# A change to a kernel

A Trainium2 kernel in raw Bass. Each change is traced through the code before it is run; then its result is given, and at the end why.

## The inputs

From the reference program:

~~~python
D_MODEL = 1024
BATCH = 1
SEQ = 512
DEPTH = 1
DEC_BATCH = 8
DEC_SEQ = 4
PAST_LEN = 256
PAGE_SIZE = 128
HEAD_DIM = 64
N_HEADS_FOX = 8
N_HEADS_DIL = 8
W_FOX = N_HEADS_FOX * HEAD_DIM
W_DIL = N_HEADS_DIL * HEAD_DIM
D_MIX = W_FOX + W_DIL
N_IN = 3 * W_FOX + 3 * W_DIL + N_HEADS_FOX
DIL_CONFIGS = ((128, 1), (512, 4), (2048, 16))
MAX_WINDOW = 2048
Q_BLOCK = 128
N_BUCKETS = 32
MAX_DISTANCE = 2048
N_KEYS = 128
N_EXPERTS = N_KEYS * N_KEYS
PEER_HEADS = 8
PEER_TOPK = 16
D_QUERY = 256
PEER_BLOCK = 256
RMS_EPS = 1e-6
FORGET_BIAS_INIT = 3.0
kernel_name = "hymba_fox_dilated_peer_step"
_drawn_inputs = setup_inputs
def setup_inputs(seed: int = 0) -> dict:
    key = jax.random.key(seed)
    ks = jax.random.split(key, 24)
    f32 = jnp.float32
    n_pages = PAST_LEN // PAGE_SIZE
    n_used = DEC_BATCH * n_pages
    n_pool = n_used + max(1, n_used // 4)
    win_buf = min(MAX_WINDOW, PAST_LEN)
    def nrm(k, shape, scale):
        return jax.random.normal(k, shape, f32) * scale
    return {
        "x_prompt": nrm(ks[0], (BATCH, SEQ, D_MODEL), 1.0),
        "x_sample": nrm(ks[1], (DEC_BATCH, DEC_SEQ, D_MODEL), 1.0),
        "cache_k_fox": nrm(ks[2], (DEPTH, n_pool, PAGE_SIZE, N_HEADS_FOX, HEAD_DIM), 1.0),
        "cache_v_fox": nrm(ks[3], (DEPTH, n_pool, PAGE_SIZE, N_HEADS_FOX, HEAD_DIM), 1.0),
        "cache_logf_fox": jax.nn.log_sigmoid(FORGET_BIAS_INIT + nrm(ks[4], (DEPTH, n_pool, PAGE_SIZE, N_HEADS_FOX), 1.0)),
        "cache_k_win": nrm(ks[5], (DEPTH, DEC_BATCH, win_buf, N_HEADS_DIL, HEAD_DIM), 1.0),
        "cache_v_win": nrm(ks[6], (DEPTH, DEC_BATCH, win_buf, N_HEADS_DIL, HEAD_DIM), 1.0),
        "page_table": jax.random.permutation(ks[7], n_pool)[:n_used].reshape(DEC_BATCH, n_pages).astype(jnp.int32),
        "g_attn": 1.0 + nrm(ks[8], (DEPTH, D_MODEL), 0.02),
        "w_in": nrm(ks[9], (DEPTH, D_MODEL, N_IN), D_MODEL ** -0.5),
        "b_fgate": FORGET_BIAS_INIT + nrm(ks[10], (DEPTH, N_HEADS_FOX), 0.1),
        "g_out_fox": 1.0 + nrm(ks[11], (DEPTH, W_FOX), 0.02),
        "g_out_dil": 1.0 + nrm(ks[12], (DEPTH, W_DIL), 0.02),
        "w_out": nrm(ks[13], (DEPTH, D_MIX, D_MODEL), D_MIX ** -0.5),
        "rel_bias": nrm(ks[14], (N_BUCKETS, N_HEADS_DIL), 0.5),
        "g_ffn": 1.0 + nrm(ks[15], (DEPTH, D_MODEL), 0.02),
        "w_query": nrm(ks[16], (DEPTH, D_MODEL, PEER_HEADS * D_QUERY), D_MODEL ** -0.5),
        "sub_keys": nrm(ks[17], (DEPTH, 2, N_KEYS, D_QUERY // 2), (D_QUERY // 2) ** -0.5),
        "u_experts": nrm(ks[18], (DEPTH, N_EXPERTS, D_MODEL), D_MODEL ** -0.5),
        "v_experts": nrm(ks[19], (DEPTH, N_EXPERTS, D_MODEL), (PEER_HEADS * PEER_TOPK) ** -0.5),
        "g_final": 1.0 + nrm(ks[20], (D_MODEL,), 0.02),
    }
def setup_inputs(seed=0):
    import zlib
    import numpy as np
    out = dict(_drawn_inputs(seed))
    spreads = {}
    factors = {'g_out_fox': 16.925, 'g_out_dil': 17.678, 'g_ffn': 30.288, 'g_final': 8.715}
    for name, (base, spread) in spreads.items():
        noise = np.random.default_rng([zlib.crc32(name.encode()), seed]).standard_normal(out[name].shape)
        drawn = base * np.exp(spread * noise) if base else spread * noise
        out[name] = jnp.asarray(drawn.astype(out[name].dtype))
    for name, factor in factors.items():
        out[name] = (out[name] * factor).astype(out[name].dtype)
    return out
~~~

## The kernel

This version passes the check below. Parts that the changes do not touch are left out, as marked.

~~~python
import math
import numpy as np
import concourse.bass as bass
from concourse import mybir
from contextlib import ExitStack
F32 = mybir.dt.float32
F32R = mybir.dt.float32r
U32 = mybir.dt.uint32
BF16 = mybir.dt.bfloat16
ACT = mybir.ActivationFunctionType
ALU = mybir.AluOpType
AX = mybir.AxisListType
P = 128
D = 1024
KD = D // P
SEQ, DEC_B, DEC_S, PAST = 512, 8, 4, 256
PAGE = 128
NS = DEC_B * DEC_S
NT = SEQ + NS
TT = SEQ // P + 1
NTP = TT * P
HALF = NT // 2
HD, NH = 64, 8
# ... lines 24 to 30 left out
SCALE8 = HD ** 0.5
# ... lines 32 to 35 left out
GT = 4
# ... lines 37 to 39 left out
SR = NSLOT // SG
# ... lines 41 to 43 left out
def build(nc, A, O):
# ... lines 45 to 48 left out
    def sb(stack, name, shape, dt=F32, side="left"):
        return stack.enter_context(nc.sbuf_tensor(name, shape, dt, side=side))
    def ps(stack, name, shape):
        return stack.enter_context(nc.psum_tensor(name, shape, F32))
# ... lines 53 to 58 left out
    with ctx:
# ... lines 60 to 65 left out
        mid_hi = sb(persistent, "mid_hi", [P, KD, NT], F32R)
        mid_lo = sb(persistent, "mid_lo", [P, KD, NT], F32R)
# ... lines 68 to 75 left out
        def late_sem(name):
            late_sems.append(nc.alloc_semaphore(name=name))
            return late_sems[-1]
# ... lines 79 to 81 left out
        def pipelined_norm(sems, source, row_of, slot_tiles, gain, stat, root, rtmp, sq, tp, hi, lo):
# ... lines 83 to 121 left out
            def half_split_lo(dve, n):
# ... lines 123 to 125 left out
                nc.vector.tensor_tensor(lo[:, k0:k0 + 4, t * P:t * P + r], tp[n % 3][:, :, :r],
                                        hi[:, k0:k0 + 4, t * P:t * P + r].bitcast(F32), ALU.subtract).then_inc(split_lo, 1)
# ... lines 128 to 168 left out
        def mm3(out, a_hi, a_lo, b_hi, b_lo, first, last):
            nc.tensor.matmul(out, a_hi, b_hi, start=first, stop=False)
            nc.tensor.matmul(out, a_hi, b_lo, start=False, stop=False)
            return nc.tensor.matmul(out, a_lo, b_hi, start=False, stop=last)
        def token_rows_product(st, tag, xhi, xlo, w, wld, w_dram, widths, evacuate, acc):
# ... lines 174 to 181 left out
            def on_scalar(act, chunks=range(w_tiles)):
                for chunk in chunks:
# ... lines 184 to 187 left out
                    nc.scalar.activation(whi[:, u, :, :n], w[:, u, :, :n], ACT.Copy).then_inc(hi_done, 1)
            def split_lo(dve, chunk):
                dve.wait_ge(hi_done, chunk + 1)
                u, n = chunk % 2, widths[chunk]
                nc.vector.tensor_tensor(wlo[:, u, :, :n], w[:, u, :, :n], whi[:, u, :, :n].bitcast(F32),
                                        ALU.subtract).then_inc(lo_done, 1)
# ... lines 194 to 229 left out
        with ExitStack() as st:
            x_in = sb(st, "x_in", [P, TT, D])
            gain = sb(st, "a_gain", [P, D])
# ... lines 233 to 245 left out
            def _(sp):
# ... lines 247 to 250 left out
                sp.dma_start(gain[:], A["g_attn_row"].broadcast_to([P, D])).then_inc(gain_ld, 16)
# ... lines 252 to 268 left out
            norm = pipelined_norm(n_sems, source, row_of, (0, 1), gain, stat, root, rtmp, sq, tp, xhi, xlo)
            @block.scalar
            def _(act):
# ... lines 272 to 274 left out
                def between(n):
# ... lines 276 to 278 left out
                    if n == 7:
                        act.wait_ge(t_mm, 2)
                        nc.scalar.activation(brow[:, :SEQ], bp[:, :SEQ], ACT.Copy, scale=SCALE8).then_inc(t_ev, 1)
                        nc.scalar.activation(brow[:, SEQ:], bp[:, SEQ:], ACT.Copy, scale=SCALE8).then_inc(t_ev, 1)
# ... lines 283 to 310 left out
        with ExitStack() as st:
# ... lines 312 to 332 left out
            def project_on_scalar(act):
                act.sem_inc(ev_done, 2)
                def split(m, u):
                    act.wait_ge(wld[u], 16 * m + 16)
                    act.wait_ge(mm_done, 2 * m + u + 1)
                    nc.scalar.activation(whi[:, u], w[:, u], ACT.Copy).then_inc(hi_done, 1)
                def turn(m, last):
                    split(m, 1)
                    act.wait_ge(mm_done, 2 * m + 3)
                    nc.scalar.activation(qkT[:, 2 * m, :].rearrange("p (a b) -> p a b", a=2),
                                         zp[0][:, :, :HALF], ACT.Copy).then_inc(ev_done, 1)
# ... lines 344 to 351 left out
                    nc.scalar.activation(kz[:].rearrange("p (a b) -> p a b", a=2),
                                         zp[1][:, :, :HALF], ACT.Copy).then_inc(ev_done, 1)
# ... lines 354 to 369 left out
            def project_on_vector(dve):
# ... lines 371 to 373 left out
                def split(m, u):
                    dve.wait_ge(hi_done, 2 * m + u + 1)
                    nc.vector.tensor_tensor(wlo[:, u], w[:, u], whi[:, u].bitcast(F32), ALU.subtract).then_inc(lo_done, 1)
# ... lines 377 to 386 left out
                for k in range(0, KD, 2):
                    pair = slice(k, k + 2)
                    nc.vector.tensor_tensor(wlo[:, 0, pair], w[:, 0, pair], whi[:, 0, pair].bitcast(F32),
                                            ALU.subtract).then_inc(first_split, 1)
                dve.wait_ge(first_split, KD // 2)
# ... lines 392 to 428 left out
        with ExitStack() as st:
# ... lines 430 to 439 left out
            def values_on_scalar(act):
# ... lines 441 to 443 left out
                nc.scalar.activation(ge[:], ga[:], ACT.Exp, scale=-1.0).then_inc(f_act, 1)
# ... lines 445 to 499 left out
        UC = PAST + NS
# ... lines 501 to 508 left out
        T = sb(paged, "T", [P, 4, UC])
# ... lines 510 to 526 left out
        with ExitStack() as st:
# ... lines 528 to 544 left out
            S = [ps(st, f"S{i}", [P, SEQ]) for i in range(4)]
# ... lines 546 to 559 left out
            def attend_on_gpsimd(pool):
# ... lines 561 to 563 left out
                nc.gpsimd.memset(T[:], NEG).then_inc(sam["clear"], 1)
# ... lines 565 to 577 left out
                for g in range(DEC_B // GB):
                    for bi in range(GB):
                        rws = slice(NS * bi, NS * (bi + 1))
                        past = bass.AP(bias_dram.tensor, NH * DIST + SEQ - 1 - PAST, [[DIST, NH], [-1, DEC_S], [1, PAST]])
                        pool.dma_start(T[rws, 2 + g, :PAST], past).then_inc(sam["dil"], 16)
                        new = bass.AP(bias_dram.tensor, NH * DIST + SEQ - 1, [[DIST, NH], [-1, DEC_S], [1, DEC_S]])
                        c0 = PAST + DEC_S * (GB * g + bi)
                        pool.dma_start(T[rws, 2 + g, c0:c0 + DEC_S], new).then_inc(sam["dil"], 16)
# ... lines 586 to 618 left out
            def attend_on_tensor(pe):
                pe.wait_ge(const_ev, 1)
                def scores(s):
# ... lines 622 to 633 left out
                    if j < FOX:
                        for u in range(2):
                            nc.tensor.matmul(S[s % 2 * 2 + u][:, max(i - 1, 0) * P:n], identr[:], causalr[:, 0 if i else P:],
                                             start=False, stop=True, skip_group_check=True).then_inc(s_mm, 1)
                def turn(s):
# ... lines 639 to 647 left out
                    for u in range(2):
                        for k in range(s % QB + 1):
                            cols = slice(k * P, (k + 1) * P)
                            last = nc.tensor.transpose(TE[u][:, cols], E[:, s % RE, u, cols], ident[:])
# ... lines 652 to 682 left out
            def attend_on_vector(dve):
                nc.vector.memset(ones[:], 1.0).then_inc(ones_set, 1)
                def maxima(s):
                    j, i = s // QB, s % QB
                    n = (i + 1) * P
                    for u in range(2):
# ... lines 689 to 694 left out
                        nc.vector.tensor_tensor_reduce(
                            out=E[:, s % RE, u, :n], in0=S[s % 2 * 2 + u][:, :n], in1=bias, scale=-1.0 / SCALE8, scalar=3.0e38,
# ... lines 697 to 705 left out
                def split_lo(j):
                    dve.wait_ge(o_hi, j + 1)
                    nc.vector.scalar_tensor_tensor(mid_lo[:, j, :SEQ], OT[j % 2][:], gO[:, j:j + 1], mid_hi[:, j, :SEQ].bitcast(F32),
                                                   ALU.mult, ALU.subtract).then_inc(o_lo, 1)
# ... lines 710 to 727 left out
            def attend_on_scalar(act):
                act.wait_ge(const_ld, 16)
                nc.scalar.activation(causalr[:], causal[:], ACT.Copy)
                nc.scalar.activation(identr[:], ident[:], ACT.Copy).then_inc(const_ev, 1)
                def exponentials(s):
                    n = (s % QB + 1) * P
                    for u in range(2):
                        act.wait_ge(max_done, 2 * s + u + 1)
                        nc.scalar.activation(E[:, s % RE, u, :n], E[:, s % RE, u, :n], ACT.Exp, bias=negm[:, s, u:u + 1], scale=-1.0,
                                             accum_out=den[:, s, u:u + 1]).then_inc(e_done, 1)
                def split_hi(j):
# ... lines 739 to 745 left out
                    nc.scalar.activation(mid_hi[:, j, :SEQ], OT[j % 2][:], ACT.Copy, scale=gO[:, j:j + 1]).then_inc(o_hi, 1)
                exponentials(0)
                exponentials(1)
                for s in range(STEPS):
                    for u in range(2):
                        if kept_by_scalar(s, u):
                            out, acc = keep_turned(act, s, u)
                            nc.scalar.activation(out, acc, ACT.Copy).then_inc(kept_a, 1)
# ... lines 754 to 782 left out
                attend_on_vector(dve)
        vw = sb(persistent, "vw", [P, GT, D], side="right")
# ... lines 785 to 790 stand in the diff
            o_s = sb(st, "o_s", [NS, D])
            sq_s = sb(st, "sq_s", [NS, 512])
            full_s = sb(st, "full_s", [P, KD, NS])
            hmask = sb(st, "hmask", [P, NH])
            sel = sb(st, "sel", [P, 2, NS])
            L = sb(st, "sL", [P, 2, UC])
            E = sb(st, "sE", [P, 2, UC])
            ET = sb(st, "sET", [P, 2, NPG + 1, P])
            negm = sb(st, "snegm", [P, 4])
# ... lines 800 to 806 stand in the diff
            s = sam
            stats = TP[1][:, NPG, 0:2 * (TT - 1)]
# ... lines 809 to 817 left out
            def _(sp):
                for u in range(2):
                    sp.dma_start(w_out[:, u], A["w_out"][u]).then_inc(w_out_loaded[u], 16)
# ... lines 821 to 829 left out
            def _(dve):
# ... lines 831 to 842 left out
                for g in range(2):
                    dve.wait_ge(s["scan"], g + 1)
                    nc.vector.tensor_scalar(T[:, g, :PAST], lg[:, g, :PAST], -SCALE8, None, ALU.mult).then_inc(s["T"], 1)
                    for bi in range(GB):
                        rws = slice(NS * bi, NS * (bi + 1))
                        c0 = PAST + DEC_S * (GB * g + bi)
                        nc.vector.scalar_tensor_tensor(T[rws, g, c0:c0 + DEC_S], lg[rws, g, PAST:], -SCALE8, newmask[rws],
                                                       ALU.mult, ALU.add).then_inc(s["T"], 1)
                def logits(i):
                    if i == 0:
                        dve.wait_ge(s["T"], 2 * (GB + 1))
                    if i >= 2:
# ... lines 855 to 861 stand in the diff
                    if i + 1 < 4:
                        logits(i + 1)
                    dve.wait_ge(s["t_mm"], i + 1)
                    if i >= 2:
                        dve.wait_ge(s["pv"], i - 1)
# ... lines 867 to 872 stand in the diff
                        dve.wait_ge(s["os"], i - 1)
                    nc.vector.scalar_tensor_tensor(
# ... lines 875 to 877 left out
                nc.vector.tensor_tensor(full_s[:], turned_o, gO[:].unsqueeze(2).broadcast_to([P, KD, NS]), ALU.mult).then_inc(s["turn"], 1)
                dve.wait_ge(s["turn"], 3)
                nc.vector.tensor_tensor(mid_lo[:, :, SEQ:], full_s[:], mid_hi[:, :, SEQ:].bitcast(F32), ALU.subtract)
            @block.scalar
            def _(act):
                for i in range(4):
                    act.wait_ge(s["l"], i + 1)
                    if i >= 2:
# ... lines 886 to 891 stand in the diff
                act.wait_ge(s["stat"], 3)
                for kind in range(2):
# ... lines 894 to 898 left out
                nc.scalar.activation(mid_hi[:, :, SEQ:], full_s[:], ACT.Copy).then_inc(s["turn"], 1)
            @block.tensor
            def _(pe):
                def scores(i):
# ... lines 903 to 907 left out
                    for c in range(4):
                        nc.tensor.matmul(S[i % 2][:, PAST:], qd[kind][:, c, GB * g:GB * (g + 1), :],
                                         qkT[:, 2 * (kind * 4 + c) + 1, SEQ:], start=c == 0, stop=c == 3)
                    pe.wait_ge((kld, kwin)[kind][g], 16 * GB * (NPG, 1)[kind])
                    for c in range(4):
                        for bi in range(GB):
                            b = GB * g + bi
                            last = nc.tensor.matmul(S[i % 2][NS * bi:NS * (bi + 1), :PAST], qd[kind][:, c, b, :], kc[:, b, c, :],
                                                    start=c == 0, stop=c == 3)
                    last.then_inc(s["s_mm"], 1)
                def select(i):
# ... lines 919 to 924 stand in the diff
                                                start=True, stop=True)
                last.then_inc(s["stat"], 1)
                scores(0)
                for i, (kind, g) in enumerate(units):
# ... lines 929 to 933 left out
                    if i >= 2:
                        pe.wait_ge(s["et"], i - 1)
# ... lines 936 to 941 stand in the diff
                    nc.tensor.matmul(OP[i % 2][:], ET[:, i % 2, NPG], v[:, TT - 1, kind * 512:(kind + 1) * 512],
                                     start=True, stop=False, skip_group_check=True)
# ... lines 944 to 954 left out
                for kind in range(2):
                    pe.wait_ge(s["oev"], kind + 1)
# ... lines 957 to 962 stand in the diff
        nc.all_engine_barrier()
        h = sb(persistent, "h", [P, TT, D], side="right")
        tables = ExitStack()
# ... lines 966 to 975 left out
        query = ExitStack()
        x2hi, x2lo = mid_hi, mid_lo
        UR = 4
        uw = sb(query, "uw", [P, UR, KD, P])
        uhi = sb(query, "uhi", [P, 2, KD, P], F32R)
        ulo = sb(query, "ulo", [P, 2, KD, P], F32R)
        ge = sb(query, "gelu_out", [P, 2, TD])
        iota = sb(query, "iota", [P, P])
        pick = ExitStack()
# ... lines 985 to 988 left out
        early = ExitStack()
        w_q = sb(early, "qw", [P, 2, KD, P])
# ... lines 991 to 993 left out
        q_hi = sb(early, "qwhi", [P, 2, KD, P], F32R)
        q_lo = sb(early, "qwlo", [P, 2, KD, P], F32R)
# ... lines 996 to 1008 stand in the diff
            out_lo = sb(st, "po_wlo", [P, 2, KD, CW], F32R)
            partial = sb(st, "po_partial", [P, 2, CW])
            mroot, mtmp = (sb(st, "m_" + n, [P, TT, 2]) for n in ("root", "tmp"))
            stat, part_sum, root2, rtmp2 = (sb(st, "f_" + n, [P, TT]) for n in ("stat", "part", "root", "rtmp"))
            sq2 = sb(st, "f_sq", [P, BEFORE])
# ... lines 1014 to 1020 stand in the diff
            SCALES = ("dve", "act", "dve", "act", "pool")
        def group_of(t):
            return next(g for g, (a, b) in enumerate(NORM_GROUPS) if t < b)
        def x2_row(t):
            return x2r[:, 0] if t == 0 else x2r[:NS, 1] if t == TT - 1 else scaled[:, t - 1]
        def half_of(n):
            t, k0 = n // 2, n % 2 * 4
            return slice(k0, k0 + 4), slice(t * P, t * P + rows(t)), rows(t)
        def out_on_sync(sp):
            sp.dma_start(h[:, 0:TT - 1, :], A["x_prompt"].rearrange("(t p) d -> p t d", p=P)).then_inc(h_loaded, 16)
# ... lines 1031 to 1037 stand in the diff
            sp.dma_start(keys[:], A["sub_keys"]).then_inc(keys_loaded, 16)
            for r in range(UR):
                sp.dma_start(uw[:, r], A["u_experts"][r]).then_inc(u_load[r], 16)
        def out_on_scalar(act):
# ... lines 1042 to 1054 stand in the diff
            split(2)
            split(3)
            for u in range(2):
                act.wait_ge(w_q_loaded[u], 16)
                nc.scalar.activation(q_hi[:, u], w_q[:, u], ACT.Copy).then_inc(po["q_split"], 1)
            for i in range(2):
                act.wait_ge(u_load[i], 16)
                nc.scalar.activation(uhi[:, i], uw[:, i], ACT.Copy).then_inc(u_hi, 1)
            def front_squares(t):
                r = rows(t)
                act.wait_ge(po["out"], FINAL - TT + t + 1)
# ... lines 1066 to 1070 left out
            def last_squares(t):
                r = rows(t)
                act.wait_ge(po["out"], FINAL + t + 1)
# ... lines 1074 to 1076 left out
                nc.scalar.activation(sq2[:r, :CW], h[:r, t, BEFORE:], ACT.Square, accum_out=stat[:r, t:t + 1]).then_inc(fs["squared"], 1)
# ... lines 1078 to 1081 left out
            def split_hi(n):
                k, cols, r = half_of(n)
                act.wait_ge(fs["turned"], n + 1)
                nc.scalar.activation(x2hi[:, k, cols], tp2[n % 3][:, :, :r], ACT.Copy).then_inc(fs["split_hi"], 1)
            def row(t):
                act.wait_ge(fs["inverted"], group_of(t) + 1)
                act.wait_ge(fs["gained"], FINAL + t + 1)
                nc.scalar.activation(x2_row(t), x2_row(t), ACT.Copy, scale=stat[:, t:t + 1]).then_inc(scaled_by["act"], 1)
# ... lines 1090 to 1109 left out
        def out_on_gpsimd(pool):
            def gained(chunk, t):
                r = rows(t)
                cols = slice(chunk * CW, (chunk + 1) * CW)
                pool.wait_ge(po["out"], chunk * TT + t + 1)
                nc.gpsimd.tensor_tensor(x2_row(t)[:r, cols], h[:r, t, cols], gain2[:r, cols], ALU.mult).then_inc(fs["gained"], 1)
            pool.sem_inc(u_lo, 2)
            pool.wait_ge(po["gain"], 16)
            for chunk in range(CHUNKS - 1):
                for t in range(TT):
                    gained(chunk, t)
                    if chunk == CHUNKS - 2 and 1 <= t <= 2:
                        pool.wait_ge(u_hi, t)
                        nc.gpsimd.tensor_tensor(ulo[:, t - 1], uw[:, t - 1], uhi[:, t - 1].bitcast(F32), ALU.subtract).then_inc(u_lo, 1)
            for t in range(TT):
                gained(CHUNKS - 1, t)
            t = TT - 1
            pool.wait_ge(fs["inverted"], group_of(t) + 1)
            pool.wait_ge(fs["gained"], FINAL + t + 1)
# ... lines 1129 to 1135 stand in the diff
                r = rows(t)
                cols = slice(chunk * CW, (chunk + 1) * CW)
                n = chunk * TT + t
                dve.wait_ge(po["mm"], n + 1)
                nc.vector.scalar_tensor_tensor(partial[:r, n % 2], out_acc[t][:r, 0], mstat[:r, t, 0:1], h[:r, t, cols],
                                               ALU.mult, ALU.add).then_inc(po["half"], 1)
                dve.wait_ge(po["half"], n + 1)
                nc.vector.scalar_tensor_tensor(h[:r, t, cols], out_acc[t][:r, 1], mstat[:r, t, 1:2], partial[:r, n % 2],
                                               ALU.mult, ALU.add).then_inc(po["out"], 1)
# ... lines 1145 to 1153 left out
            def split_lo(n):
                k, cols, r = half_of(n)
                dve.wait_ge(fs["split_hi"], n + 1)
                nc.vector.tensor_tensor(x2lo[:, k, cols], tp2[n % 3][:, :, :r], x2hi[:, k, cols].bitcast(F32), ALU.subtract).then_inc(fs["split_lo"], 1)
# ... lines 1158 to 1167 stand in the diff
            dve.wait_ge(po["m_inv"], 1)
            dve.wait_ge(h_loaded, 32)
            for chunk in range(CHUNKS - 1):
                for t in range(TT):
# ... lines 1172 to 1174 left out
                    if chunk == CHUNKS - 2 and t >= TT - 2:
                        u = t - (TT - 2)
                        dve.wait_ge(po["q_split"], u + 1)
                        nc.vector.tensor_tensor(q_lo[:, u], w_q[:, u], q_hi[:, u].bitcast(F32), ALU.subtract).then_inc(q_rest, 1)
# ... lines 1179 to 1201 left out
            for n in range(6, 2 * TT):
                split_lo(n)
# ... lines 1204 to 1219 stand in the diff
                pe.wait_ge(scaled_by[SCALES[t]], SCALES[:t + 1].count(SCALES[t]))
                for n in (2 * t, 2 * t + 1):
# ... lines 1222 to 1224 left out
                    for k in range(4):
                        d = (n % 2 * 4 + k) * P
# ... lines 1227 to 1233 stand in the diff
            for t in range(1, TT - 1):
                turn(t)
            return lambda: turn(TT - 1)
        hidden = ExitStack()
        hp = [ps(hidden, f"hp{i}", [P, SEQ]) for i in range(2)]
# ... lines 1239 to 1242 left out
        def u_split_hi(act, m, i, r):
            act.wait_ge(u_load[r], (m - r) * (16 // UR) + 16)
            act.wait_ge(h_mm, m + 1)
            nc.scalar.activation(uhi[:, i], uw[:, r], ACT.Copy).then_inc(u_hi, 1)
        def u_split_lo(pool, m, i, r):
            pool.wait_ge(u_hi, m + 1)
            nc.gpsimd.tensor_tensor(ulo[:, i], uw[:, r], uhi[:, i].bitcast(F32), ALU.subtract).then_inc(u_lo, 1)
        def hidden_product(pe, m, i, parts=(0, 1)):
# ... lines 1251 to 1253 left out
            for k in range(parts[0] * KD // 2, (parts[-1] + 1) * KD // 2):
                last = mm3(hp[i][:, :TD], uhi[:, i, k], ulo[:, i, k], x2hi[:, k, P:SEQ], x2lo[:, k, P:SEQ],
                           k == 0, k == KD - 1)
# ... lines 1257 to 1279 left out
        far = ExitStack()
# ... lines 1281 to 1290 left out
        names = ("tr", "trev", "cut", "oh", "dist", "first", "mm", "ev", "x2p", "tab", "dot", "act")
# ... lines 1292 to 1316 left out
        def multiply(dve, to, b, out):
            nc.vector.tensor_tensor_reduce(out=buffers[to], in0=buffers[to], in1=x2p[:, b // SG], scale=1.0, scalar=0.0,
                                           op0=ALU.mult, op1=ALU.add, accum_out=out).then_inc(gs["dot"], 1)
        with ExitStack() as st:
# ... lines 1321 to 1342 left out
            with ExitStack() as scores:
                zp = ps(scores, "qzp", [P, 2, SEQ])
                sp_ = ps(scores, "qsp", [P, 8, NK])
            gate = ExitStack()
            gp = [ps(gate, f"ggp{i}", [P, 4, P]) for i in range(2)]
            x2p = ps(gate, "x2p", [P, 2, D])
            turned_slots = [gp[i % 2][:].rearrange("p a n -> p (a n)")[:, :TD] for i in range(3)]
            wld = w_q_loaded
            names = ("hi", "lo", "mm", "ev", "smm", "sev", "read", "topk", "exin", "ex", "sum", "chain", "clr")
# ... lines 1352 to 1357 stand in the diff
                for g in range(1, SG):
                    sp.dma_start(x2r[NS * g:NS * (g + 1), 1], x2r[:NS, 1]).then_inc(x2r_spread, 16)
                sp.dma_start(slot_sum[:], A["slot_sum"]).then_inc(x2r_spread, 16)
                with sp.Fori(0, NH - 1) as j:
                    for u in range(2):
                        sp.wait_ge(qs["lo"], 2 * j + u + 3)
# ... lines 1364 to 1369 left out
                for g in range(SG):
                    cols = slice(g * SR, (g + 1) * SR)
                    sp.dma_start(spread_idx[NS * g:NS * (g + 1), :, 0], sample_idx[:, cols]).then_inc(table_spread, 16)
# ... lines 1373 to 1375 left out
                for g in range(SG):
                    cols = slice(g * SR, (g + 1) * SR)
                    sp.dma_start(spread_gate[NS * g:NS * (g + 1), :, 0], GG[:NS, TT - 1, cols]).then_inc(table_spread, 16)
                for e in range(MIX + UR + 2, QX + UR):
                    u_fetch(sp, RT * NH + e, e % UR)
            def route_on_gpsimd(pool):
                pool.sem_inc(qs["lo"], 4)
                def split(n, u):
                    pool.wait_ge(qs["hi"], n + 1)
                    nc.gpsimd.tensor_tensor(wlo[:, u], w[:, u], whi[:, u].bitcast(F32), ALU.subtract).then_inc(qs["lo"], 1)
# ... lines 1386 to 1402 left out
            def route_on_scalar(act):
# ... lines 1404 to 1408 left out
                def split(n, u, j):
                    act.wait_ge(wld[u], 16 * j + 16)
                    act.wait_ge(qs["mm"], n + 1)
                    nc.scalar.activation(whi[:, u], w[:, u], ACT.Copy).then_inc(qs["hi"], 1)
                def turn(j, last):
                    for u in range(2):
                        n = 2 * j + u
                        act.wait_ge(qs["mm"], n + 3)
                        act.wait_ge(qs["smm"], n + 1)
                        nc.scalar.activation(qT[:, u].rearrange("p (a b) -> p a b", a=2), zp[:, :, :HALF],
                                             ACT.Copy).then_inc(qs["ev"], 1)
# ... lines 1420 to 1423 left out
                        nc.scalar.activation(sc[:, u, 0:TT - 1], sp_[:, 0:TT - 1], ACT.Copy)
                        nc.scalar.activation(sc[:NS, u, TT - 1], sp_[:NS, TT - 1], ACT.Copy).then_inc(qs["sev"], 1)
# ... lines 1426 to 1430 left out
                act.sem_inc(qs["hi"], 2)
# ... lines 1432 to 1434 left out
                for e in range(QX):
                    def slots(i):
                        act.wait_ge(gs["tr"], i + 1)
                        nc.scalar.activation(slotT[:, i], turned_slots[i], ACT.Copy).then_inc(gs["trev"], 1)
# ... lines 1439 to 1444 left out
                    if e < 2:
                        act.wait_ge(qs["sev"], 2 * NH + 1)
                        act.wait_ge(x2r_spread, 16 * SG)
                        nc.scalar.activation(x2p[:, e], x2r[:, e], ACT.Copy).then_inc(gs["x2p"], 1)
# ... lines 1449 to 1452 left out
            def route_on_tensor(pe, last_turn):
                pe.sem_inc(qs["mm"], 2)
                pe.sem_inc(qs["smm"], 2)
                pe.sem_inc(h_mm, 2)
                def query_half(u, f):
                    for k in range(KD):
                        last = mm3(zp[:, f, :HALF], whi[:, u, k], wlo[:, u, k],
                                   x2hi[:, k, f * HALF:(f + 1) * HALF], x2lo[:, k, f * HALF:(f + 1) * HALF],
                                   k == 0, k == KD - 1)
                    return last
                def query(n, u):
                    pe.wait_ge(qs["lo"], n + 3)
                    pe.wait_ge(qs["ev"], n + 1)
                    for k in range(KD):
                        for f in range(2):
                            last = mm3(zp[:, f, :HALF], whi[:, u, k], wlo[:, u, k],
                                       x2hi[:, k, f * HALF:(f + 1) * HALF], x2lo[:, k, f * HALF:(f + 1) * HALF],
                                       k == 0, k == KD - 1)
                    last.then_inc(qs["mm"], 1)
# ... lines 1472 to 1481 left out
                pe.wait_ge(po["out"], FINAL + TT - 1)
# ... lines 1483 to 1489 left out
                query_half(0, 1).then_inc(qs["mm"], 1)
# ... lines 1491 to 1519 left out
            def route_on_vector(dve):
                nc.vector.memset(sc[:], 0.0).then_inc(qs["clr"], 1)
                dve.sem_inc(qs["read"], 1)
# ... lines 1523 to 1543 left out
                    dve.sem_inc(qs["read"], 1)
# ... lines 1545 to 1596 left out
                nc.vector.tensor_tensor(heads, heads, first[:].unsqueeze(2).broadcast_to([P, TT * NH, TOPK]),
                                        ALU.subtract).then_inc(qs["exin"], 1)
# ... lines 1599 to 1629 left out
        MID, FREED, SEAM, UNUSED = 17024, 63552, 99904, 162112
# ... lines 1631 to 1639 left out
        more_v = [nc.alloc_sbuf_tensor_at(f"more_v{i}", [P, D], F32,
                                          offset=(MID, FREED)[i // 2] + after_gates + i % 2 * D * 4) for i in range(GT)]
# ... lines 1642 to 1695 left out
        def round_v(act, m):
            source, landed, count = v_place(m)
            act.wait_ge(landed, count)
            nc.scalar.activation(vhi[:, m % GT], source, ACT.Copy).then_inc(xs["vhi"], 1)
        def rest_of_v(dve, m):
            dve.wait_ge(xs["vhi"], m + 1)
            nc.vector.tensor_tensor(vlo[:, m % GT], v_place(m)[0], vhi[:, m % GT].bitcast(F32), ALU.subtract).then_inc(xs["vlo"], 1)
        def round_a(act, m):
            where, _, i, _ = gates_of(m)
            act.wait_ge(xs["a"], m + 1)
            nc.scalar.activation(ahi[:, m % GT], gates[where][0][:, i], ACT.Copy).then_inc(xs["ahi"], 1)
        def rest_of_a(dve, m):
            where, _, i, _ = gates_of(m)
            dve.wait_ge(xs["ahi"], m + 1)
            nc.vector.tensor_tensor(alo[:, m % GT], gates[where][0][:, i], ahi[:, m % GT].bitcast(F32), ALU.subtract).then_inc(xs["alo"], 1)
# ... lines 1711 to 1730 left out
        def gate_on_tensor(pe):
            pe.sem_inc(gs["mm"], RING)
            def turn(pair, half, last):
                j = 2 * pair + half
                def group(i):
# ... lines 1736 to 1741 left out
                    last.then_inc(gs["mm"], 1)
# ... lines 1743 to 1746 left out
        def gate_on_gpsimd(pool):
# ... lines 1748 to 1776 left out
            pool.wait_ge(gs["mm"], NI * N2 + RING)
# ... lines 1778 to 1780 left out
        def gate_on_vector(dve):
            dve.sem_inc(gs["ev"], 2)
            def build_one_hots(j, i):
# ... lines 1784 to 1786 left out
                dve.wait_ge(gs["mm"], j * N2 + i + 1)
# ... lines 1788 to 1797 left out
            def split_lo(m, i, r):
                dve.wait_ge(u_hi, m + 1)
                nc.vector.tensor_tensor(ulo[:, i], uw[:, r], uhi[:, i].bitcast(F32), ALU.subtract).then_inc(u_lo, 1)
# ... lines 1801 to 1853 left out
        def gate_on_scalar(act):
# ... lines 1855 to 1858 left out
            def first_one_hot(j, i):
                u, r = groups[i]
                act.wait_ge(gs["cut"], 2 * j + u + 1)
                act.wait_ge(gs["mm"], j * N2 + i + 1)
# ... lines 1863 to 1867 left out
                nc.scalar.activation(oh[:, i % RING], oh[:, i % RING], ACT.Relu, scale=-1.0, bias=1.0).then_inc(gs["first"], 1)
            first_one_hot(0, 1)
            def turn(pair, half, last):
# ... lines 1871 to 1879 left out
                def group(i):
# ... lines 1881 to 1885 left out
                    act.wait_ge(gs["mm"], j * N2 + i + RING + 1)
                    nc.scalar.activation(gst[:, u, :, 4 * r:4 * r + 4].rearrange("p i t -> p t i"), gp[i % 2][:],
                                         ACT.Copy).then_inc(gs["ev"], 1)
# ... lines 1889 to 1895 left out
            for e in range(GX):
# ... lines 1897 to 1902 left out
                if e == GX - 2:
                    act.wait_ge(gs["mm"], NI * N2 + RING)
# ... lines 1905 to 1934 left out
        with ExitStack() as st:
            va = {t: ps(st, f"va{t}", [P, 2, SEQ]) for t in (1, 0, 2)}
            acc0 = ps(st, "acc0", [P, D])
            ns = {n: sem("n_" + n) for n in ("ld", "set", "tile", "sample", "first", "sum", "sq", "part", "mean", "root", "inv", "y", "y3", "chain", "out", "gain")}
# ... lines 1939 to 1953 left out
            def final_on_vector(dve):
                def add(t, source):
                    nc.vector.tensor_tensor(h[:rows(t), t], h[:rows(t), t], source, ALU.add).then_inc(ns["sum"], 1)
                def gain(t, cols=slice(0, D)):
                    nc.vector.tensor_tensor(gained[:rows(t), t, cols], h[:rows(t), t, cols], gf[:rows(t), cols], ALU.mult).then_inc(ns["gain"], 1)
# ... lines 1959 to 1985 left out
                for f, cols in enumerate(halves):
                    dve.wait_ge(ns["tile"], 3 + f)
                    nc.vector.tensor_tensor(h[:, LAST, cols], h[:, LAST, cols], va[2][:, f], ALU.add).then_inc(ns["sum"], 1)
# ... lines 1989 to 1998 left out
            def final_on_scalar(act):
                def square(t, count, cols=slice(0, D), more=0):
                    n = column[t] + more
                    nc.scalar.activation(sq[:rows(t), cols], h[:rows(t), t, cols], ACT.Square, accum_out=ssq[:rows(t), n:n + 1]).then_inc(ns["sq"], 1)
# ... lines 2003 to 2007 left out
                def scale(t, g, gains, cols=slice(0, D)):
                    act.wait_ge(ns["inv"], g + 1)
                    act.wait_ge(ns["gain"], gains)
                    n = column[t]
                    nc.scalar.activation(h[:rows(t), t, cols], gained[:rows(t), t, cols], ACT.Copy, scale=ssq[:rows(t), n:n + 1]).then_inc(ns["y"], 1)
                act.wait_ge(xs["s0"], SR * SG + 1)
                nc.scalar.activation(h[:, 0], acc0[:], ACT.Copy).then_inc(ns["first"], 1)
# ... lines 2015 to 2096 left out
            def value_on_tensor(pe):
                def product(c, t, start, stop, parts=(0, 1)):
                    cols = slice(t * P, (t + 1) * P)
# ... lines 2100 to 2186 left out
    kind = np.zeros((2, 2 * NH), np.float32)
# ... lines 2188 to 2212 left out
    onehot, kind = bias_row_constants()
# ... lines 2214 to 2255 left out
~~~

## The check

Each version is built for the chip and then run in the instruction-level simulator with its race detector on. The run must end, and the outputs must be finite and agree with the reference within bounds. A version can fail by a data race, a semaphore race, a deadlock, NaN or inf, wrong values, a read of memory that it has not written, or a refusal by the build. The simulator fills memory that was never written with NaN and refuses most reads of bytes that still belong to an earlier tile. The race detector takes semaphore waits and drains, with what follows from them, as order. Queue order serves between TensorE's matmuls and transposes, except in the row-tile case below; on another engine it does not order a compute instruction's write after an earlier compute instruction's read, whatever the distance. It also counts as data races, when nothing orders them, two engines on one PSUM bank and 32-partition quadrant, reads included; two matmuls from different row tiles of one tiling mode into one bank and quadrant; and two Pool instructions in which different Q7 cores both read or both write the same 16 partitions, the cores being counted from each operand's start partition. A wait on an engine's compute instruction covers its earlier compute instructions. Most reads of SBUF or PSUM bytes last written under another tensor's name are refused, padding included.

## Change 1, to the kernel above

~~~diff
--- before.py
+++ after.py
@@ -785,6 +785,11 @@
         w_out = vw[:].rearrange("p (u c) (k n) -> p u (c k) n", u=2, n=256)
         h_loaded = sem("h_loaded")
         w_out_loaded = [late_sem(f"w_out_ld{u}") for u in range(2)]
+        CW = 256
+        po = {n: late_sem("po_" + n) for n in ("hi", "lo", "mm", "half", "out", "gain", "m_mean", "m_root", "m_chain", "m_inv", "q_split")}
+        FREE_V = 86720
+        early_hi, early_lo = (nc.alloc_sbuf_tensor_at("po_early_" + n, [P, KD, CW], F32R, offset=FREE_V + u * KD * CW * 4)
+                              for u, n in enumerate(("hi", "lo")))
         with ExitStack() as st:
             qd[1] = sb(st, "qd1", [P, 4, DEC_B, NS])
             scan_ones = sb(st, "sones", [P, PAST + DEC_S])
@@ -800,7 +805,8 @@
             den = sb(st, "sden", [P, 4])
             rden = sb(st, "srden", [P, 4])
             Om = sb(st, "sOm", [P, 2, 512])
-            S = [ps(st, f"sS{i}", [P, UC]) for i in range(2)]
+            score_banks = [ps(st, f"sS{i}", [P, 2, CW]) for i in range(2)]
+            S = [bank[:].rearrange("p a n -> p (a n)")[:, :UC] for bank in score_banks]
             TP = [ps(st, f"sTP{i}", [P, NPG + 1, P]) for i in range(2)]
             OP = [ps(st, f"sOP{i}", [P, 512]) for i in range(2)]
             OS = [ps(st, f"sOS{i}", [NS, 512]) for i in range(2)]
@@ -855,7 +861,7 @@
                         dve.wait_ge(s["e"], i - 1)
                     dve.wait_ge(s["s_mm"], i + 1)
                     nc.vector.tensor_tensor_reduce(
-                        out=L[:, i % 2], in0=S[i % 2][:], in1=T[:, i], scale=-1.0 / SCALE8, scalar=3.0e38,
+                        out=L[:, i % 2], in0=S[i % 2], in1=T[:, i], scale=-1.0 / SCALE8, scalar=3.0e38,
                         op0=ALU.add, op1=ALU.min, accum_out=negm[:, i:i + 1]).then_inc(s["l"], 1)
                 logits(0)
                 for i in range(4):
@@ -867,6 +873,9 @@
                     nc.vector.tensor_copy(ET[:, i % 2, :NPG], TP[i % 2][:, :NPG])
                     nc.vector.tensor_copy(ET[:NS, i % 2, NPG], TP[i % 2][:NS, NPG]).then_inc(s["et"], 1)
                     nc.vector.reciprocal(rden[:, i:i + 1], den[:, i:i + 1]).then_inc(s["r"], 1)
+                    if i == 0:
+                        dve.wait_ge(po["hi"], 1)
+                        nc.vector.tensor_tensor(early_lo[:], w_out[:, 0], early_hi[:].bitcast(F32), ALU.subtract).then_inc(po["lo"], 1)
                     dve.wait_ge(s["r"], i + 1)
                     dve.wait_ge(s["pv"], i + 1)
                     if i >= 2:
@@ -886,6 +895,9 @@
                         act.wait_ge(s["t_mm"], i - 1)
                     nc.scalar.activation(E[:, i % 2], L[:, i % 2], ACT.Exp, bias=negm[:, i:i + 1], scale=-1.0,
                                          accum_out=den[:, i:i + 1]).then_inc(s["e"], 1)
+                    if i == 0:
+                        act.wait_ge(w_out_loaded[0], 16)
+                        nc.scalar.activation(early_hi[:], w_out[:, 0], ACT.Copy).then_inc(po["hi"], 1)
                 for kind in range(2):
                     act.wait_ge(s["os"], 2 * kind + 2)
                     nc.scalar.activation(o_s[:, kind * 512:(kind + 1) * 512], OS[kind][:], ACT.Copy).then_inc(s["oev"], 1)
@@ -919,6 +931,16 @@
                     kind, g = units[i]
                     pe.wait_ge(s["om"], i + 1)
                     nc.tensor.matmul(OS[kind][:], sel[:, g], Om[:, i % 2], start=g == 0, stop=g == 1).then_inc(s["os"], 1)
+                def early_product(t, kind):
+                    if kind == 0:
+                        pe.wait_ge(s["l"], 3 + t)
+                    pe.wait_ge(po["lo"], 1)
+                    cols = slice(t * P, (t + 1) * P)
+                    for k in range(4 * kind, 4 * kind + 4):
+                        last = mm3(score_banks[t][:, kind], mid_hi[:, k, cols], mid_lo[:, k, cols], early_hi[:, k], early_lo[:, k],
+                                   k == 4 * kind, k == 4 * kind + 3)
+                    if kind == 1:
+                        last.then_inc(po["mm"], 1)
                 for t in range(TT - 1):
                     for kind in range(2):
                         last = nc.tensor.matmul(stats[:, 2 * t + kind:2 * t + kind + 1], sqsum[:, kind, t * P:(t + 1) * P], ones[:, 0:1],
@@ -936,6 +958,8 @@
                     for b in range(NPG):
                         nc.tensor.transpose(TP[i % 2][:, b], E[:, i % 2, b * P:(b + 1) * P], ident[:])
                     nc.tensor.transpose(TP[i % 2][:NS, NPG], E[:, i % 2, PAST:], ident[:]).then_inc(s["t_mm"], 1)
+                    if i >= 1:
+                        early_product((i - 1) // 2, (i - 1) % 2)
                     pe.wait_ge(s["et"], i + 1)
                     if i >= 2:
                         pe.wait_ge(s["om"], i - 1)
@@ -957,6 +981,7 @@
                     for k in range(4 * kind, 4 * kind + 4):
                         last = nc.tensor.transpose(turned_o[:, k], o_s[:, k * P:(k + 1) * P], ident[:NS, :NS])
                 last.then_inc(s["turn"], 1)
+                early_product(1, 1)
         paged.close()
         attn.close()
         nc.clear_and_free_semaphores(brief_sems)
@@ -996,13 +1021,10 @@
         u_load = [sem(f"u_load{i}") for i in range(UR)]
         x2r_spread = sem("x2r_spread")
         u_hi, u_lo, h_mm, gelu_done, q_rest = (sem(n) for n in ("u_hi", "u_lo", "h_mm", "gelu_done", "q_rest"))
-        CW = 256
         CHUNKS = D // CW
         BEFORE = D - CW
         FINAL = (CHUNKS - 1) * TT
         NORM_GROUPS = ((0, 2), (2, 4), (4, TT))
-        PIECES = 4
-        PIECE = KD // PIECES
         with ExitStack() as st:
             gain2 = sb(st, "f_gain", [P, D])
             out_hi = sb(st, "po_whi", [P, 2, KD, CW], F32R)
@@ -1014,7 +1036,6 @@
             scaled = sb(st, "f_scaled", [P, TT - 2, D])
             out_acc = [ps(st, f"po_acc{t}", [P, 2, CW]) for t in range(TT)]
             tp2 = [ps(st, f"f_tp{i}", [P, 4, P]) for i in range(3)]
-            po = {n: late_sem("po_" + n) for n in ("hi", "lo", "mm", "half", "out", "gain", "m_mean", "m_root", "m_chain", "m_inv", "q_split")}
             fs = {n: late_sem("f_" + n) for n in ("cleared", "front", "squared", "based", "meaned", "rooted", "inverted", "gained", "turned",
                                                   "split_hi", "split_lo", "chain")}
             scaled_by = {n: late_sem("f_rows_" + n) for n in ("dve", "act", "pool")}
@@ -1031,7 +1052,7 @@
             sp.dma_start(h[:NS, TT - 1, :], A["x_sample"]).then_inc(h_loaded, 16)
             sp.dma_start(gain2[:], A["g_ffn_row"].broadcast_to([P, D])).then_inc(po["gain"], 16)
             for chunk in range(2, CHUNKS):
-                sp.wait_ge(po["lo"], chunk - 2 + PIECES)
+                sp.wait_ge(po["lo"], chunk - 1)
                 sp.dma_start(w_out[:, chunk % 2], A["w_out"][chunk]).then_inc(w_out_loaded[chunk % 2], 16)
             for u in range(2):
                 sp.dma_start(w_q[:, u], A["w_query"][u]).then_inc(w_q_loaded[u], 16)
@@ -1042,13 +1063,9 @@
             act.sem_inc(gelu_done, 2)
             def split(chunk):
                 act.wait_ge(w_out_loaded[chunk % 2], 16 * (chunk // 2 + 1))
-                if chunk >= 2:
+                if chunk > 2:
                     act.wait_ge(po["mm"], (chunk - 1) * TT)
                 nc.scalar.activation(out_hi[:, chunk % 2], w_out[:, chunk % 2], ACT.Copy).then_inc(po["hi"], 1)
-            act.wait_ge(w_out_loaded[0], 16)
-            for p in range(PIECES):
-                k = slice(p * PIECE, (p + 1) * PIECE)
-                nc.scalar.activation(out_hi[:, 0, k], w_out[:, 0, k], ACT.Copy).then_inc(po["hi"], 1)
             split(1)
             act.wait_ge(po["m_mean"], 1)
             nc.scalar.activation(mroot[:], mstat[:], ACT.Sqrt).then_inc(po["m_root"], 1)
@@ -1129,7 +1146,7 @@
             nc.gpsimd.tensor_scalar(x2_row(t), x2_row(t), stat[:rows(t), t:t + 1], None, ALU.mult).then_inc(scaled_by["pool"], 1)
         def out_on_vector(dve):
             def split(chunk):
-                dve.wait_ge(po["hi"], chunk + PIECES)
+                dve.wait_ge(po["hi"], chunk + 1)
                 nc.vector.tensor_tensor(out_lo[:, chunk % 2], w_out[:, chunk % 2], out_hi[:, chunk % 2].bitcast(F32),
                                         ALU.subtract).then_inc(po["lo"], 1)
             def add_to_h(chunk, t):
@@ -1158,10 +1175,6 @@
             nc.vector.tensor_scalar(mstat[:], mstat[:], 1.0 / (NH * HD), EPS, ALU.mult, ALU.add).then_inc(po["m_mean"], 1)
             nc.vector.memset(part_sum[:], 1.0)
             nc.vector.memset(stat[:], 1.0).then_inc(fs["cleared"], 1)
-            for p in range(PIECES):
-                k = slice(p * PIECE, (p + 1) * PIECE)
-                dve.wait_ge(po["hi"], p + 1)
-                nc.vector.tensor_tensor(out_lo[:, 0, k], w_out[:, 0, k], out_hi[:, 0, k].bitcast(F32), ALU.subtract).then_inc(po["lo"], 1)
             split(1)
             dve.wait_ge(po["m_root"], 1)
             rsqrt_refined(dve, mstat[:], mroot[:], mtmp[:], po["m_chain"]).then_inc(po["m_inv"], 1)
@@ -1204,16 +1217,15 @@
         def out_on_tensor(pe):
             def products(chunk, t):
                 cols = slice(t * P, t * P + rows(t))
-                if t == 0 and chunk:
-                    pe.wait_ge(po["lo"], chunk + PIECES)
+                if t == 0:
+                    pe.wait_ge(po["lo"], chunk + 1)
                 if chunk:
                     pe.wait_ge(po["out"], (chunk - 1) * TT + t + 1)
                 for kind in range(2):
                     for k in range(4 * kind, 4 * kind + 4):
-                        if t == 0 and chunk == 0 and k % PIECE == 0:
-                            pe.wait_ge(po["lo"], k // PIECE + 1)
+                        w_hi, w_lo = (out_hi[:, chunk % 2, k], out_lo[:, chunk % 2, k]) if chunk else (early_hi[:, k], early_lo[:, k])
                         last = mm3(out_acc[t][:rows(t), kind], mid_hi[:, k, cols], mid_lo[:, k, cols],
-                                   out_hi[:, chunk % 2, k], out_lo[:, chunk % 2, k], k == 4 * kind, k == 4 * kind + 3)
+                                   w_hi, w_lo, k == 4 * kind, k == 4 * kind + 3)
                 last.then_inc(po["mm"], 1)
             def turn(t):
                 r = rows(t)
@@ -1227,7 +1239,7 @@
                         last = nc.tensor.transpose(tp2[n % 3][:, k, :r], x2_row(t)[:r, d:d + P], ident[:r, :r])
                     last.then_inc(fs["turned"], 1)
             for chunk in range(CHUNKS):
-                for t in range(TT):
+                for t in range(0 if chunk else 2, TT):
                     products(chunk, t)
                     if chunk == CHUNKS - 1 and t == TT - 2:
                         turn(0)
@@ -1352,6 +1364,7 @@
             qs = {n: sem("q_" + n) for n in names}
             qs["c"] = keys_loaded
             def route_on_sync(sp):
+                sp.wait_ge(po["mm"], TT)
                 sp.dma_start(iota[:], A["iota"]).then_inc(qs["c"], 16)
                 assert RT % UR == 0 and QX % UR == 0
                 sp.wait_ge(scaled_by["pool"], 1)
~~~

### Trace

**1. Hunks in order.**
- Hunk 1 moves `CW` and `po` up. It adds `early_hi`/`early_lo`, `[P, KD, CW]` F32R, at bytes 86720 and 94912.
- The PSUM tensors `sS0`/`sS1` become `[P, 2, CW]`, with `S` a flattened view of the first `UC` columns. The logits read changes from `S[i % 2][:]` to `S[i % 2]`.
- DVE at i == 0 gains the `early_lo` subtraction. ACT at i == 0 gains the `early_hi` copy.
- PE gains `early_product(t, kind)`, called in trips i = 1, 2, 3 and once at the end.
- The output stage drops `PIECES`, the `po` allocation there and the pieced chunk-0 split. `po["lo"]`/`po["hi"]` thresholds change, and chunk 0 runs only t = 2..4.
- `route_on_sync` gains `sp.wait_ge(po["mm"], TT)`.

**2. Shapes.** `UC` = 256 + 32 = 288. A score bank has 2 × 256 = 512 fp32 columns, which is 2 KiB, one bank; the view takes columns 0..287. `[P, 288]` would also occupy one bank, so PSUM use does not grow. The matmul outputs `S[i % 2][:, PAST:]` and `S[i % 2][NS * bi:..., :PAST]` slice the view legally.

**3. Do the early SBUF bytes overwrite something live?** Each of the two tensors is 8 × 256 × 4 = 8192 bytes, so the range is 86720..103104. The name `FREE_V` points at `v`, whose printed use in this stage is `v[:, TT - 1, ...]`. Four tiles of 1024 fp32 make exactly 16384 bytes, which would leave the fifth tile untouched. The declaration of `v` is left out, so its base cannot be confirmed. Within the pair, each is written before it is read: ACT writes `early_hi` and increments `po["hi"]`, DVE waits for 1, writes `early_lo` and increments `po["lo"]`, and PE does `pe.wait_ge(po["lo"], 1)`.

**4. Can the new waits deadlock?** ACT after exp 0 waits `w_out_loaded[0], 16`, which SP's first DMA in this block provides. DVE at i = 0 has already issued `logits(1)`, then waits `po["hi"], 1`; ACT reaches that copy after exp 0 without any later DVE result.
PE calls (0,0) in trip 1 and waits `s["l"], 3`. That needs `logits(2)`, which DVE issues in its trip 1 before its `t_mm` wait for trip 1. It also needs the scores of unit 2. PE lines 929 to 933 are left out; the printed pattern `scores(0)` before the loop fits issuing the next unit's scores at the head of a trip. The transposes of trip 1 precede the early product, so `t_mm` is not held back. Call (1,0) in trip 3 waits l >= 4, after `logits(3)`. No cycle appears in the printed lines.

**5. PSUM conflicts in the score banks.** Unit 2 is the last user of bank 0, unit 3 of bank 1. The waits 3 + t cover the DVE reads of those very units before the first early write. Between the calls for one bank PE alone touches it. Kind 0 starts at k = 0 and ends at k = 3; kind 1 starts with `k == 4`. Its start clears the bank's written bits but not data, as the Trainium skill's PSUM page says, and the kind-0 group is already complete, so its sums survive. Row tiles do not differ, since all of these contract over 128 partitions.

**6. Counters.** `po["mm"]` gets 1 for t = 0 (in trip 2) and 2 for t = 1 (at the end). Chunk 0 then raises it to 5, as before. `po["hi"]` and `po["lo"]` reach 1 early and 2 at `split(1)`; `split(chunk)` on DVE waits chunk + 1, which fits. `po` uses `late_sem`, while the clear between stages names `brief_sems`.

**7. Removed waits.** The chunk-0 `lo` waits go with the pieces; PE waited `po["lo"], 1` in the earlier block. `split(2)` on ACT no longer waits on `mm`: slot 0 of `out_hi` had no earlier reader, since chunk 0 uses `early_hi`. `split(3)` still waits 2 × 5 = 10, covering chunk 1's reads of slot 1. The reload of `w_out[:, 0]` waits lo >= 1, after both reads of the old weights. The reload of slot 1 waits lo >= 2, after chunk 1's split.

**8. Later writers over the early bytes.** Chunk 0 with t = 2..4 still reads `early_hi`/`early_lo` in the output stage. The added `po["mm"], TT` wait holds `iota` back. Placement of `uw` and the others is left out, so no overlap can be claimed.

**9. Who reads the early products, and under what name?** Writer: `mm3(score_banks[t][:, kind], ...)`, whose tensors are `sS0` and `sS1`, opened with the sample stage's `st`. Reader in the output stage: `out_acc[t][:r, 0]` and `out_acc[t][:r, 1]` in `add_to_h`. There `out_acc` is a fresh list from `ps(st, f"po_acc{t}", [P, 2, CW])`, an unchanged line for all five t.
For chunk 0, PE now runs `range(0 if chunk else 2, TT)`, so t = 2, 3, 4 write `po_acc2..4`. No printed line writes `po_acc0` or `po_acc1` before DVE's first trip.

**10. The first trip by hand.** DVE, chunk 0, t = 0, n = 0: `dve.wait_ge(po["mm"], 1)` is met at once by the early product. The instruction then reads `out_acc[0][:r, 0]`, tensor `po_acc0`. If the allocator puts `po_acc0` on the bank that `sS0` held, the numbers are physically right, and the matching shape shows that this is intended. But those bytes were last written under the name `sS0`, and the check refuses such a read. If the bank differs, the bytes belong to some other earlier tensor or were never written, also refused. Chunk 1's product cannot supply the write first: it waits `po["out"], 1` for t = 0, which comes only after this read.

**11. Weighing.** The sample stage's waits close on the printed lines, and the SBUF placements rest on unseen lines. The read of `po_acc0` happens on every schedule, in the first `add_to_h`, with no write under its name. The forecast is a refused read of bytes that still belong to an earlier tensor.

Verdict before the run: it reads memory that it has not written, or goes out of bounds (chance of passing: 10 in 100).

### Result

The version read memory that it had not written, or went out of bounds.

~~~text
RuntimeError: Attempt to read data for psum tensor po_acc0 (id: 30) accessed memory that's potentially conflicting with
  - sS0 (line 52, 
~~~

## Why change 1 failed

Another version passed the same check. Against the failing version:

~~~diff
--- before.py
+++ after.py
@@ -788,6 +788,8 @@
         CW = 256
         po = {n: late_sem("po_" + n) for n in ("hi", "lo", "mm", "half", "out", "gain", "m_mean", "m_root", "m_chain", "m_inv", "q_split")}
         FREE_V = 86720
+        early_sums = ExitStack()
+        score_banks = [ps(early_sums, f"po_acc{i}", [P, 2, CW]) for i in range(2)]
         early_hi, early_lo = (nc.alloc_sbuf_tensor_at("po_early_" + n, [P, KD, CW], F32R, offset=FREE_V + u * KD * CW * 4)
                               for u, n in enumerate(("hi", "lo")))
         with ExitStack() as st:
@@ -805,7 +807,6 @@
             den = sb(st, "sden", [P, 4])
             rden = sb(st, "srden", [P, 4])
             Om = sb(st, "sOm", [P, 2, 512])
-            score_banks = [ps(st, f"sS{i}", [P, 2, CW]) for i in range(2)]
             S = [bank[:].rearrange("p a n -> p (a n)")[:, :UC] for bank in score_banks]
             TP = [ps(st, f"sTP{i}", [P, NPG + 1, P]) for i in range(2)]
             OP = [ps(st, f"sOP{i}", [P, 512]) for i in range(2)]
@@ -1034,12 +1035,13 @@
             stat, part_sum, root2, rtmp2 = (sb(st, "f_" + n, [P, TT]) for n in ("stat", "part", "root", "rtmp"))
             sq2 = sb(st, "f_sq", [P, BEFORE])
             scaled = sb(st, "f_scaled", [P, TT - 2, D])
-            out_acc = [ps(st, f"po_acc{t}", [P, 2, CW]) for t in range(TT)]
+            out_acc = score_banks + [ps(st, f"po_acc{t}", [P, 2, CW]) for t in range(2, TT)]
             tp2 = [ps(st, f"f_tp{i}", [P, 4, P]) for i in range(3)]
             fs = {n: late_sem("f_" + n) for n in ("cleared", "front", "squared", "based", "meaned", "rooted", "inverted", "gained", "turned",
                                                   "split_hi", "split_lo", "chain")}
             scaled_by = {n: late_sem("f_rows_" + n) for n in ("dve", "act", "pool")}
             SCALES = ("dve", "act", "dve", "act", "pool")
+        early_sums.close()
         def group_of(t):
             return next(g for g, (a, b) in enumerate(NORM_GROUPS) if t < b)
         def x2_row(t):
~~~

The early products are written through `mm3(score_banks[t][:, kind], ...)`, where `score_banks` is `ps(st, f"sS{i}", [P, 2, CW])`, closed with the sample stage. The output stage still makes all five accumulators afresh, `ps(st, f"po_acc{t}", [P, 2, CW]) for t in range(TT)`, while PE starts chunk 0 at `range(0 if chunk else 2, TT)`. Nothing writes `po_acc0` before DVE's first `add_to_h`: its `po["mm"]` wait for 1 is already met by `early_product(0, 1)`, and it reads `out_acc[t][:r, 0]`. The message names that pair, `po_acc0` against `sS0`. The deciding rule is the check's own: most reads of SBUF or PSUM bytes last written under another tensor's name are refused, and this DVE read is one of them.

The repair allocates `po_acc0` and `po_acc1` once, in `early_sums`, uses them as `score_banks` and passes them on in `out_acc = score_banks + [...]`; `early_sums.close()` comes after the other accumulators exist. It cures the fault, since one allocation now gives write and read the same bank and the same tensor name.

The message shows `po_acc0` overlapping `sS0`, and both are one-bank tiles of 512 fp32, so a chip would likely read the right sums there (not run). No address is printed for `po_acc1`, so harm on a chip stays unclear.

The trace in hindsight. Steps 9 and 10 decided it: the writer's name `sS0`, the reader's `po_acc0`, and the `mm` wait met by the early product. Recounted: 288 of 512 columns in a 2 KiB bank; 2 × 8192 bytes from 86720 end at 103104; `mm` reaches 2 early and 5 after chunk 0, and `split(3)` waits 10. Steps 3, 4 and 8 rested partly on left-out lines: the base of `v`, the head of the PE trip, later placements. The passing version keeps those lines, so its pass settles them for the simulator. The message settles step 10's either-or: the bank last belonged to `sS0`.

To carry over. When a change moves the first write of an accumulator into an earlier stage, check that the later reader uses the same allocation, kept open until the later stage's other accumulators are placed, and not a new tensor of the same shape.
